# Encoder kernel: the split of weight unit 5 moved into the attention head loop, and the merged-tail handoff into GEMM 16 reordered and made finer

A Trainium2 kernel in raw Bass, reviewed for correctness before it was run.

## The reference

~~~python
import jax, jax.numpy as jnp
from jax import lax
import numpy as np
D_MODEL = 1024
BATCH = 1
SEQ = 512
DEPTH = 1
HEAD_DIM = 64
A_Q_HEADS = 6
A_KV_HEADS = 2
A_GROUPS = A_Q_HEADS // A_KV_HEADS
B_Q_HEADS = 6
B_KV_HEADS = 2
B_GROUPS = B_Q_HEADS // B_KV_HEADS
M_HEADS = 4
N_MEM = 256
GRID_W = 64
Q_BLOCK = 128
WINDOW = 128
ROPE_THETA = 10000.0
N_BRANCHES = 3
N_EXPERTS = 32
TOP_K = 4
D_EXPERT = D_MODEL
SWIGLU_ALPHA = 1.702
SWIGLU_LIMIT = 7.0
MOE_BLOCK = 128
EPS = 1e-6
A_Q = A_Q_HEADS * HEAD_DIM
A_KV = A_KV_HEADS * HEAD_DIM
B_Q = B_Q_HEADS * HEAD_DIM
B_KV = B_KV_HEADS * HEAD_DIM
M_Q = M_HEADS * HEAD_DIM
GATE_W = N_BRANCHES * D_MODEL
IN_WIDTH = A_Q + 2 * A_KV + B_Q + 2 * B_KV + M_Q + GATE_W
kernel_name = "hybrid_gated_gqa_window_memory_moe_encoder"
def rmsnorm(x, g):
    xf = x.astype(jnp.float32)
    y = xf * lax.rsqrt(jnp.mean(xf * xf, axis=-1, keepdims=True) + EPS)
    return (y * g.astype(jnp.float32)).astype(x.dtype)
def rope(x, pos):
    d = x.shape[-1]
    inv = ROPE_THETA ** (-jnp.arange(0, d, 2, dtype=jnp.float32) / d)
    ang = pos.astype(jnp.float32)[:, None] * inv[None, :]
    cos, sin = jnp.cos(ang), jnp.sin(ang)
    xf = x.astype(jnp.float32)
    x1, x2 = xf[..., : d // 2], xf[..., d // 2:]
    return jnp.concatenate([x1 * cos - x2 * sin, x2 * cos + x1 * sin], axis=-1).astype(x.dtype)
def axial_rope(x, rows, cols):
    half = x.shape[-1] // 2
    return jnp.concatenate([rope(x[..., :half], rows), rope(x[..., half:], cols)], axis=-1)
def heads_q(t, kv, g):
    b, s, _ = t.shape
    return t.reshape(b, s, kv, g, HEAD_DIM).transpose(0, 2, 3, 1, 4)
def heads_kv(t, kv):
    b, s, _ = t.shape
    return t.reshape(b, s, kv, HEAD_DIM).transpose(0, 2, 1, 3)
def merge_heads(o):
    b, kv, g, s, d = o.shape
    return o.transpose(0, 3, 1, 2, 4).reshape(b, s, kv * g * d)
def global_gqa(q, k, v):
    b, kv, g, s, d = q.shape
    nb = s // Q_BLOCK
    scale = d ** -0.5
    qb = jnp.moveaxis(q.reshape(b, kv, g, nb, Q_BLOCK, d), 3, 0)
    def block(qi):
        sc = jnp.einsum('bkgqd,bksd->bkgqs', qi, k).astype(jnp.float32) * scale
        p = jax.nn.softmax(sc, axis=-1).astype(v.dtype)
        return jnp.einsum('bkgqs,bksd->bkgqd', p, v)
    o = lax.map(block, qb)
    return jnp.moveaxis(o, 0, 3).reshape(b, kv, g, s, d)
def window_gqa_sink(q, k, v, sink):
    b, kv, g, s, d = q.shape
    nb = s // Q_BLOCK
    scale = d ** -0.5
    pad = ((0, 0), (0, 0), (Q_BLOCK, Q_BLOCK), (0, 0))
    kp = jnp.pad(k, pad).reshape(b, kv, nb + 2, Q_BLOCK, d)
    vp = jnp.pad(v, pad).reshape(b, kv, nb + 2, Q_BLOCK, d)
    band = lambda t: jnp.concatenate([t[:, :, :-2], t[:, :, 1:-1], t[:, :, 2:]], axis=3)
    kw, vw = band(kp), band(vp)
    qb = q.reshape(b, kv, g, nb, Q_BLOCK, d)
    sc = jnp.einsum('bkgnqd,bknsd->bkgnqs', qb, kw).astype(jnp.float32) * scale
    blk = jnp.arange(nb)[:, None, None] * Q_BLOCK
    qpos = blk + jnp.arange(Q_BLOCK)[None, :, None]
    kpos = blk - Q_BLOCK + jnp.arange(3 * Q_BLOCK)[None, None, :]
    valid = (jnp.abs(kpos - qpos) <= WINDOW) & (kpos >= 0) & (kpos < s)
    sc = jnp.where(valid, sc, jnp.finfo(jnp.float32).min)
    sink_col = jnp.broadcast_to(sink.astype(jnp.float32).reshape(1, kv, g, 1, 1, 1), sc.shape[:-1] + (1,))
    p = jax.nn.softmax(jnp.concatenate([sc, sink_col], axis=-1), axis=-1)[..., :-1]
    o = jnp.einsum('bkgnqs,bknsd->bkgnqd', p.astype(v.dtype), vw)
    return o.reshape(b, kv, g, s, d)
def memory_attention(q, km, vm):
    scale = q.shape[-1] ** -0.5
    sc = jnp.einsum('bhsd,bhnd->bhsn', q, km).astype(jnp.float32) * scale
    p = jax.nn.softmax(sc, axis=-1).astype(vm.dtype)
    return jnp.einsum('bhsn,bhnd->bhsd', p, vm)
def moe(h, w_router, b_router, w_gu, b_gu, w_down, b_down):
    bn, s, d = h.shape
    t = bn * s
    ht = h.reshape(t, d)
    logits = (ht @ w_router + b_router).astype(jnp.float32)
    top_v, top_i = lax.top_k(logits, TOP_K)
    gate = jax.nn.softmax(top_v, axis=-1)
    a = t * TOP_K
    flat_e = top_i.reshape(a)
    flat_tok = jnp.repeat(jnp.arange(t, dtype=jnp.int32), TOP_K)
    flat_w = gate.reshape(a)
    order = jnp.argsort(flat_e)
    se = flat_e[order]
    counts = jnp.bincount(flat_e, length=N_EXPERTS)
    padded = (counts + MOE_BLOCK - 1) // MOE_BLOCK * MOE_BLOCK
    start = jnp.cumsum(counts) - counts
    pend = jnp.cumsum(padded)
    pstart = pend - padded
    dest = pstart[se] + jnp.arange(a) - start[se]
    p_rows = a + N_EXPERTS * MOE_BLOCK
    nb = p_rows // MOE_BLOCK
    row_tok = jnp.zeros((p_rows,), jnp.int32).at[dest].set(flat_tok[order])
    row_w = jnp.zeros((p_rows,), jnp.float32).at[dest].set(flat_w[order])
    blk_e = jnp.minimum(jnp.searchsorted(pend, jnp.arange(nb) * MOE_BLOCK, side='right'), N_EXPERTS - 1)
    xs = ht[row_tok].reshape(nb, MOE_BLOCK, d)
    def expert_block(args):
        xb, e = args
        gu = xb @ w_gu[e] + b_gu[e]
        g = jnp.minimum(gu[:, :D_EXPERT], SWIGLU_LIMIT)
        lin = jnp.clip(gu[:, D_EXPERT:], -SWIGLU_LIMIT, SWIGLU_LIMIT)
        act = g * jax.nn.sigmoid(SWIGLU_ALPHA * g) * (lin + 1.0)
        return act @ w_down[e] + b_down[e]
    ys = lax.map(expert_block, (xs, blk_e)).reshape(p_rows, d)
    y = jax.ops.segment_sum(ys * row_w[:, None].astype(ys.dtype), row_tok, num_segments=t)
    return y.reshape(bn, s, d)
def setup_inputs(seed: int = 0) -> dict:
    key = jax.random.key(seed)
    ks = jax.random.split(key, 24)
    f32 = jnp.float32
    w = lambda k, shape, fan_in: jax.random.normal(k, shape, f32) * fan_in ** -0.5
    gain = lambda k, shape: 1.0 + 0.02 * jax.random.normal(k, shape, f32)
    small = lambda k, shape, sc: sc * jax.random.normal(k, shape, f32)
    L = DEPTH
    return {
        "x": jax.random.normal(ks[0], (BATCH, SEQ, D_MODEL), f32),
        "mem": jax.random.normal(ks[1], (BATCH, N_MEM, D_MODEL), f32),
        "norm_mix": gain(ks[2], (L, D_MODEL)),
        "w_in": w(ks[3], (L, D_MODEL, IN_WIDTH), D_MODEL),
        "q_norm_a": gain(ks[4], (L, HEAD_DIM)),
        "k_norm_a": gain(ks[5], (L, HEAD_DIM)),
        "sink_b": small(ks[6], (L, B_Q_HEADS), 0.5),
        "norm_mem": gain(ks[7], (L, D_MODEL)),
        "w_mem_kv": w(ks[8], (L, D_MODEL, 2 * M_Q), D_MODEL),
        "w_branch_a": w(ks[9], (L, A_Q, D_MODEL), A_Q),
        "w_branch_b": w(ks[10], (L, B_Q, D_MODEL), B_Q),
        "w_branch_m": w(ks[11], (L, M_Q, D_MODEL), M_Q),
        "w_out": w(ks[12], (L, D_MODEL, D_MODEL), D_MODEL),
        "norm_ffn": gain(ks[13], (L, D_MODEL)),
        "w_router": w(ks[14], (L, D_MODEL, N_EXPERTS), D_MODEL),
        "b_router": small(ks[15], (L, N_EXPERTS), 0.01),
        "w_gate_up": w(ks[16], (L, N_EXPERTS, D_MODEL, 2 * D_EXPERT), D_MODEL),
        "b_gate_up": small(ks[17], (L, N_EXPERTS, 2 * D_EXPERT), 0.02),
        "w_down": w(ks[18], (L, N_EXPERTS, D_EXPERT, D_MODEL), D_EXPERT),
        "b_down": small(ks[19], (L, N_EXPERTS, D_MODEL), 0.02),
        "norm_final": gain(ks[20], (D_MODEL,)),
    }
def reference(x, mem, norm_mix, w_in, q_norm_a, k_norm_a, sink_b, norm_mem, w_mem_kv,
              w_branch_a, w_branch_b, w_branch_m, w_out, norm_ffn, w_router, b_router,
              w_gate_up, b_gate_up, w_down, b_down, norm_final):
    bn, s, d = x.shape
    n_rows = s // GRID_W
    pos = jnp.arange(s, dtype=jnp.int32)
    rows = jnp.repeat(jnp.arange(n_rows, dtype=jnp.int32), GRID_W, total_repeat_length=s)
    cols = pos % GRID_W
    widths = [A_Q, A_KV, A_KV, B_Q, B_KV, B_KV, M_Q]
    cuts, acc = [], 0
    for wd in widths:
        acc += wd
        cuts.append(acc)
    for l in range(DEPTH):
        h = rmsnorm(x, norm_mix[l])
        proj = h @ w_in[l]
        q_a, k_a, v_a, q_b, k_b, v_b, q_m, gates = jnp.split(proj, cuts, axis=-1)
        q_a = axial_rope(rmsnorm(heads_q(q_a, A_KV_HEADS, A_GROUPS), q_norm_a[l]), rows, cols)
        k_a = axial_rope(rmsnorm(heads_kv(k_a, A_KV_HEADS), k_norm_a[l]), rows, cols)
        y_a = merge_heads(global_gqa(q_a, k_a, heads_kv(v_a, A_KV_HEADS)))
        q_b = rope(heads_q(q_b, B_KV_HEADS, B_GROUPS), pos)
        k_b = rope(heads_kv(k_b, B_KV_HEADS), pos)
        y_b = merge_heads(window_gqa_sink(q_b, k_b, heads_kv(v_b, B_KV_HEADS), sink_b[l]))
        kv_m = rmsnorm(mem, norm_mem[l]) @ w_mem_kv[l]
        k_m, v_m = jnp.split(kv_m, 2, axis=-1)
        o_m = memory_attention(heads_kv(q_m, M_HEADS), heads_kv(k_m, M_HEADS), heads_kv(v_m, M_HEADS))
        y_m = o_m.transpose(0, 2, 1, 3).reshape(bn, s, M_Q)
        g_a, g_b, g_m = jnp.split(jax.nn.sigmoid(gates), N_BRANCHES, axis=-1)
        merged = g_a * (y_a @ w_branch_a[l]) + g_b * (y_b @ w_branch_b[l]) + g_m * (y_m @ w_branch_m[l])
        x = x + merged @ w_out[l]
        x = x + moe(rmsnorm(x, norm_ffn[l]), w_router[l], b_router[l], w_gate_up[l], b_gate_up[l],
                    w_down[l], b_down[l])
    return rmsnorm(x, norm_final)
_drawn_inputs = setup_inputs
def setup_inputs(seed=0):
    import zlib
    import numpy as np
    out = dict(_drawn_inputs(seed))
    spreads = {}
    factors = {'norm_mix': 3.018,
     'q_norm_a': 6.422,
     'k_norm_a': 7.023,
     'sink_b': 61.576,
     'norm_mem': 5.471,
     'b_gate_up': 18.361,
     'b_down': 21.312,
     'norm_final': 8.678,
     'norm_ffn': 4.428,
     'b_router': 6.634}
    for name, (base, spread) in spreads.items():
        noise = np.random.default_rng([zlib.crc32(name.encode()), seed]).standard_normal(out[name].shape)
        drawn = base * np.exp(spread * noise) if base else spread * noise
        out[name] = __import__('jax').numpy.asarray(drawn.astype(out[name].dtype))
    for name, factor in factors.items():
        out[name] = (out[name] * factor).astype(out[name].dtype)
    return out
~~~

## The kernel before

This version passed the check below.

Parts that the change does not touch are left out, as marked.

~~~python
from contextlib import ExitStack
import numpy as np
import concourse.bass as bass
from concourse import mybir
ALU = mybir.AluOpType
ACT = mybir.ActivationFunctionType
AX_X = mybir.AxisListType.X
F32 = mybir.dt.float32
F32R = mybir.dt.float32r
BF16 = mybir.dt.bfloat16
I32 = mybir.dt.int32
U32 = mybir.dt.uint32
P = 128
D = 1024
SEQ = 512
TB = SEQ // P
KD = D // P
N_MEM = 256
MB = N_MEM // P
HD = 64
N_Q = 6
GROUPS = 3
M_HEADS = 4
GRID_W = 64
EPS = 1e-6
SCALE = HD ** -0.5
MASKED = -1e30
N_EXP = 32
TOP_K = 4
ALPHA = 1.702
LIMIT = 7.0
SLOTS = 96
MAX_JOBS = (SEQ * TOP_K + N_EXP * (SLOTS - 1)) // SLOTS + 1
MOST_BLOCKS = -(-SEQ // SLOTS)
MIN_PAIRS = SEQ * TOP_K // SLOTS // 2
NJ = MAX_JOBS + MAX_JOBS % 2 + 1
QA, KA, VA = 0, 384, 512
QB, KB, VB = 640, 1024, 1152
QM, GATES = 1280, 1536
COLS = 512
UNIT = KD * COLS
W_ROPE = 4 * TB * HD
CONST_W = 3 * P + 8 + 2 * P
# ... lines 44 to 78 left out
def encoder_kernel(nc, x, mem, norm_mix, w_in, q_norm_a, k_norm_a, sink_b, norm_mem, w_mem_kv,
# ... lines 80 to 82 left out
    with ctx:
        KIB = 1024
        base = -(-nc.sbuf_base // 32) * 32
        ctx.enter_context(nc.sbuf_tensor("whole_sbuf", [P, (nc.sbuf_usable_end - base - 64) // 4], F32))
        def sb(name, shape, dt, at):
            return nc.alloc_sbuf_tensor_at(name, shape, dt, offset=base + at)
        def sem(name):
            return ctx.enter_context(nc.semaphore(name))
# ... lines 91 to 102 left out
        h_hi = sb("h_hi", [P, KD, SEQ], F32R, 128 * KIB)
        h_lo = sb("h_lo", [P, KD, SEQ], F32R, 144 * KIB)
        mem_hi = sb("mem_hi", [P, KD, N_MEM], F32R, 160 * KIB)
        mem_lo = sb("mem_lo", [P, KD, N_MEM], F32R, 168 * KIB)
# ... lines 107 to 214 left out
        ps = ctx.enter_context(nc.psum_tensor("ps", [P, 8, 512], F32))
        h2_rows = nc.dram_tensor("h2_rows", (SEQ + SLOTS, D), F32).ap()
        x_rows = nc.dram_tensor("x_rows", (SEQ + SLOTS, D), F32).ap()
# ... lines 218 to 269 left out
        m_hi_done = sem("m_hi_done")
        m_lo_done = sem("m_lo_done")
        x2_done = sem("x2_done")
        sq2_done = sem("sq2_done")
# ... lines 274 to 343 left out
        UNITS = 18
        BANK = [0 if u == 3 else 4 * (u % 2) for u in range(18)]
        UNIT_K = [KD] * 4 + [KD, 3, KD, 3, KD, 2] * 2 + [KD, KD]
        UNIT_TB = [TB, TB, TB, MB] + [TB] * 14
        GEMMS = [0]
# ... lines 349 to 354 left out
        def halves(u):
            mid = (UNIT_K[u] + 1) // 2
            return ((0, mid), (mid, UNIT_K[u]))
        def split_high(act, u):
            if u >= 2:
                act.wait_ge(gemm_ps, GEMMS[u - 1])
            for a, b in halves(u):
                act.wait_ge(*((first_in, 16) if u == a == 0 else (raw_in[u % 2], RAW_BASE[u])))
                nc.scalar.activation(wh[u % 2][:, a * COLS:b * COLS], raw[u % 2][:, a * COLS:b * COLS],
                                     ACT.Copy).then_inc(wh_done, 1)
        def split_low(dve, u, parts=(0, 1)):
            for n in parts:
                a, b = halves(u)[n]
# ... lines 368 to 370 left out
        HEADS = [("a", GROUPS * g + j, g, j) for g in range(2) for j in range(GROUPS)]
        HEADS += [("m", m // 2 + GROUPS * (m % 2), m % 2, 6 + m // 2) for m in range(M_HEADS)]
        HEADS += [("b", GROUPS * g + j, g, GROUPS + j) for g in range(2) for j in range(GROUPS)]
        NH = len(HEADS)
        FIRST = {n: "amb".index(HEADS[n][0]) for n in range(NH) if n == 0 or HEADS[n][0] != HEADS[n - 1][0]}
        FIRST_B = M_HEADS + N_Q
        WIDTH = {"m": N_MEM, "a": SEQ, "b": 3 * P}
        PAIRS = (GROUPS, M_HEADS // 2, GROUPS)
        PREP_BANKS = [0, 4, 7, 11]
        PREP_LOW = [0, 4, 7, 11]
        PREP_HIGH = [0, 3, 5, 8]
        def window(qb):
            lo, hi = max(qb - 1, 0), min(qb + 2, TB)
            return lo, hi, lo - (qb - 1)
        wgu = w_gate_up[0].rearrange("e (k p) n -> e p k n", p=P)
        wdn = w_down[0].rearrange("e (k p) n -> e p k n", p=P)
        PARTS, HALF = 12, UNIT // 2
        RAW_SLOTS, SPLIT_SLOTS = 8, 6
        LEAD = 4
# ... lines 390 to 402 left out
        POOL_PARTS = (1, 5, 9)
        DVE_PARTS = tuple(p for p in range(PARTS) if p not in POOL_PARTS)
# ... lines 405 to 411 left out
        CHAIN, FIRST_CHAIN = 3, 1
        block = ctx.enter_context(nc.Block())
        @block.sync
        def _(sp):
# ... lines 416 to 418 left out
            def load_unit(u):
                if u >= 2:
                    sp.wait_ge(wl_done, 2 * (u - 1))
                for dst, src in unit_parts(u):
                    sp.dma_start(dst, src).then_inc(raw_in[u % 2], 16)
            mid = KD // 2
            sp.dma_start(kview(raw[0], KD, COLS)[:, 0:mid, :], w_in_k[:, 0:mid, 0:COLS]).then_inc(first_in, 16)
            sp.dma_start(kview(raw[0], KD, COLS)[:, mid:, :], w_in_k[:, mid:, 0:COLS]).then_inc(raw_in[0], 16)
            load_unit(1)
            for t in range(MB):
# ... lines 429 to 496 left out
        def _(act):
# ... lines 498 to 501 left out
            for k in range(KD):
                act.wait_ge(tr_ps, k + 1)
                nc.scalar.activation(h_hi[:, k, :], ps[:, k, :], ACT.Identity, scale=gains[:, k:k + 1]).then_inc(h_hi_done, 1)
            split_high(act, 0)
            for t in range(TB):
                act.wait_ge(x_in[t], 16)
                nc.scalar.activation(x_squares[:, t, :], x_sb[:, t, :], ACT.Square, accum_out=row_ss[:, t:t + 1]).then_inc(sq_done, 1)
            split_high(act, 1)
            act.wait_ge(mem_in, 16 * MB)
            for t in range(MB):
# ... lines 512 to 523 left out
            def take_proj(u, pieces, row=0):
                for t in range(UNIT_TB[u]):
                    if u == 0 and t == 2:
                        take_mem()
                    act.wait_ge(gemm_ps, GEMMS[u] + t + 1)
                    for dst, a, b in pieces(t):
                        src, n = ps[:, BANK[u] + t, a:b], b - a
                        if n == N_Q * HD:
                            dst = dst.rearrange("p (j g d) -> p g j d", g=2, d=HD)
                            src = src.rearrange("p (g j d) -> p g j d", g=2, d=HD)
                        ins = nc.scalar.activation(dst, src, ACT.Copy, scale=row_rstd[:, row + t:row + t + 1])
                    ins.then_inc(proj_done, 1)
            take_proj(0, lambda t: [(proj[:, t, QA:KA], 0, 384), (proj[:, t, KA:VA], 384, 512)])
            split_high(act, 2)
            act.wait_ge(ms_ready, 2)
            nc.scalar.activation(head_rt[:], head_ss[:], ACT.Sqrt).then_inc(rt_ready, 1)
            take_proj(1, lambda t: [(proj[:, t, VA:QB], 0, 128), (proj[:, t, QB:KB], 128, 512)])
            split_high(act, 3)
            take_proj(2, lambda t: [(proj[:, t, 2 * COLS:3 * COLS], 0, COLS)])
            split_high(act, 4)
            split_high(act, 5)
            def prepare(b):
                for j in range(PAIRS[b]):
                    act.wait_ge(qk_ps, PREP_BANKS[b] + j + 1)
                    nc.scalar.activation(q_t[0:HD, j, :], ps[0:HD, 4 + j, :], ACT.Copy).then_inc(qk_low, 1)
                act.wait_ge(qk_ps, PREP_BANKS[b + 1])
                nc.scalar.activation(k_t[:], ps[:, 4 + PAIRS[b], :], ACT.Copy).then_inc(qk_low, 1)
            def exps(n):
                kind = HEADS[n][0]
                w = WIDTH[kind]
                for half in range(2):
                    act.wait_ge(max_ready, 2 * n + half + 1)
                    for qb in range(2 * half, 2 * half + 2):
                        if n:
                            act.wait_ge(pt_ps, TB * (n - 1) + qb + 1)
                        nc.scalar.activation(probs[:, qb, 0:w], ps[:, qb, 0:w], ACT.Exp, bias=neg_max[:, n % 2, qb:qb + 1],
                                             scale=SCALE, accum_out=row_sum[:, n % 2, qb:qb + 1]).then_inc(exp_done, 1)
                    if kind == "b":
                        h, qs = HEADS[n][1], slice(2 * half, 2 * half + 2)
                        nc.scalar.activation(sink_exp[:, n % 2, qs], neg_max[:, n % 2, qs], ACT.Exp,
                                             bias=sinks[:, h:h + 1]).then_inc(sink_done, 1)
            def take_probs_t(n):
# ... lines 566 to 568 left out
                for qb in range(TB):
                    act.wait_ge(pt_ps, TB * n + qb + 1)
                    lo, hi = window(qb)[:2] if kind == "b" else (0, WIDTH[kind] // P)
                    nc.scalar.activation(probs_t[:, lo:hi, qb * P:(qb + 1) * P],
                                         ps[:, 4 + qb % 2, 0:(hi - lo) * P].rearrange("p (c q) -> p c q", q=P),
                                         ACT.Copy).then_inc(pt_done, 1)
            def take_y(n):
# ... lines 576 to 578 left out
                                     ACT.Copy).then_inc(y_done, 1)
            act.wait_ge(q_zero, 1)
            prepare(0)
            act.wait_ge(gemm_ps, GEMMS[4])
            take_proj(3, lambda t: [(kv_mem[:, t, :], 0, COLS)], row=TB)
            exps(0)
            for n in range(NH):
                take_probs_t(n)
                if n + 1 in FIRST:
                    take_y(n)
                    act.wait_ge(score_ps, TB * (n + 1))
                    prepare(FIRST[n + 1])
                    exps(n + 1)
                elif n + 1 < NH:
                    exps(n + 1)
                    take_y(n)
                else:
                    take_y(n)
            act.wait_ge(y_done, NH)
            nc.scalar.activation(y_hi[:], y_t[:], ACT.Copy).then_inc(y_hi_done, 1)
            def take_merged(ks):
                for k in ks:
                    act.wait_ge(mt_ps, k + 1)
                    nc.scalar.activation(h_hi[:, k, :], ps[:, k, :], ACT.Copy).then_inc(m_hi_done, 1)
            for i in range(6):
                g = 4 + 2 * i
                for t in range(TB):
                    act.wait_ge(gemm_ps, GEMMS[g] + t + 1)
                    if i:
                        act.wait_ge(gated_done, TB * (i - 1) + t + 1)
                    nc.scalar.activation(gate_sb[:, t, :], ps[:, t, :], ACT.Sigmoid, scale=row_rstd[:, t:t + 1]).then_inc(gate_done, 1)
                if i == 5:
                    take_merged(range(KD // 2))
                split_high(act, g + 2)
                split_high(act, g + 3)
            take_merged(range(KD // 2, KD))
            def moe_high(i, m):
                wait_raw(act, i, m)
# ... lines 617 to 687 left out
        def _(pool):
# ... lines 689 to 705 left out
            to_parts(slice(0, 96))
            for lo in (32, 64):
                take_off(slice(lo, lo + 32))
                to_parts(slice(lo, lo + 32))
            take_off(slice(64, 96))
            to_parts(slice(64, 96))
            nc.gpsimd.memset(q_t[:], 0.0).then_inc(q_zero, 1)
            def gather(n, s):
                nc.gpsimd.indirect_dma_start(out=xg[s][:], out_offset=None, in_=h2_rows,
                                             in_offset=bass.IndirectOffsetOnAxis(ap=slot_row[:, s:s + 1], axis=0)).then_inc(xg_in[s], 16)
            def mark(marks):
# ... lines 717 to 730 left out
            with pool.Fori(0, n_pairs) as i:
                for b in range(2):
# ... lines 733 to 743 left out
                    nc.gpsimd.indirect_dma_start(out=x_rows, out_offset=bass.IndirectOffsetOnAxis(ap=slot_row[:, b:b + 1], axis=0),
                                                 in_=y_sb[:], in_offset=None, compute_op=ALU.add).then_inc(added, 16)
            pool.wait_ge(added, n_pairs * 32 + 16)
            for s in range(2):
                pool.wait_ge(xg_in[s], n_pairs * 16 + 16 * (1 - s))
        @block.vector
        def _(dve):
# ... lines 751 to 754 left out
            for k in range(KD):
                dve.wait_ge(h_hi_done, k + 1)
                nc.vector.scalar_tensor_tensor(out=h_lo[:, k, :], in0=ps[:, k, :], scalar=gains[:, k:k + 1],
                                               in1=h_hi[:, k, :].bitcast(F32), op0=ALU.mult, op1=ALU.subtract).then_inc(h_lo_done, 1)
            split_low(dve, 0)
            split_low(dve, 1)
            dve.wait_ge(sq_done, TB + MB)
            nc.vector.tensor_scalar(row_ms[:, 0:6], row_ss[:, 0:6], 1.0 / D, EPS, ALU.mult, ALU.add).then_inc(ms_ready, 1)
            dve.wait_ge(rt_ready, 1)
            nc.vector.reciprocal(row_rstd[:, 0:6], row_rt[:, 0:6]).then_inc(rstd_ready, 1)
            for q in range(KD // 2):
# ... lines 766 to 770 left out
                ins.then_inc(h_lo_done, 1)
            split_low(dve, 2)
            dve.wait_ge(rope_in, 16 * 10)
            dve.wait_ge(proj_done, TB)
# ... lines 775 to 787 left out
            def rotate(t, c0, table, by_cos, by_sin, groups):
# ... lines 789 to 791 left out
                                                 table[:, 0, t, :].rearrange("p (h d) -> p h d", h=1).to_broadcast([P, 8, HD]), ALU.mult))
                for s in range(2):
                    o = by_sin[:].rearrange("p (h g s w) -> p h g s w", g=groups, s=2, w=w)[:, :, :, s, :]
                    a = v.rearrange("p (h g s w) -> p h g s w", g=groups, s=2, w=w)[:, :, :, 1 - s, :]
                    m = table[:, 1, t, :].rearrange("p (h g s w) -> p h g s w", h=1, g=groups, s=2, w=w)[:, :, :, s, :]
                    step.inc(nc.vector.tensor_tensor(o, a, m.to_broadcast([P, 8, groups, w]), ALU.mult))
                dve.wait_ge(dve_chain, step.n)
                total = nc.vector.tensor_tensor(v, by_cos[:], by_sin[:], ALU.add)
                if table is rope_b and t == TB - 1:
                    total.then_inc(rope_done, 1)
                else:
                    step.link(total)
            for t in range(TB):
                rotate(t, QA, rope_sb, rope_cos, rope_sin, 2)
            nc.vector.tensor_scalar(sinks8[:], sinks[:].rearrange("p (h a) -> p h a", a=1).to_broadcast([P, N_Q, TB]), 1.0 / SCALE, None,
                                    ALU.mult).then_inc(rope_done, 1)
            split_low(dve, 3)
            split_low(dve, 4)
            split_low(dve, 5)
            def prepare(b):
                for j in range(PAIRS[b]):
                    dve.wait_ge(qk_ps, PREP_BANKS[b] + j + 1)
                    nc.vector.tensor_copy(q_t[HD:P, GROUPS + j, :], ps[HD:P, 4 + j, :]).then_inc(qk_high, 1)
            def maxima(n, half):
                kind, h = HEADS[n][:2]
                qs = slice(2 * half, 2 * half + 2)
                dve.wait_ge(score_ps, TB * n + 2 * half + 2)
                m = head_max[:, n % 2, qs]
                step.link(nc.vector.tensor_reduce(m, ps[:, qs, 0:WIDTH[kind]], AX_X, ALU.max))
                if kind == "b":
                    step.link(nc.vector.tensor_tensor(m, m, sinks8[:, h, qs], ALU.max))
                nc.vector.tensor_scalar(neg_max[:, n % 2, qs], m, -SCALE, None, ALU.mult).then_inc(max_ready, 1)
            def normalise(n, half):
                kind = HEADS[n][0]
                qs = slice(2 * half, 2 * half + 2)
                total = row_sum[:, n % 2, qs]
                dve.wait_ge(exp_done, TB * n + 2 * half + 2)
# ... lines 829 to 832 left out
                for qb in range(2 * half, 2 * half + 2):
                    p = probs[:, qb, 0:WIDTH[kind]]
                    nc.vector.tensor_scalar(p, p, row_inv[:, n % 2, qb:qb + 1], None, ALU.mult).then_inc(probs_ready, 1)
            dve.wait_ge(q_zero, 1)
            for n in range(NH):
                if n in FIRST:
                    if n:
                        dve.wait_ge(score_ps, TB * n)
                    prepare(FIRST[n])
                for half in range(2):
                    maxima(n, half)
                for half in range(2):
                    normalise(n, half)
                if n < TB:
                    dve.wait_ge(proj_done, 3 * TB)
                    if n == 0:
                        dve.wait_ge(rope_b_in, 16)
                    rotate(n, QB, rope_b, rope_b_cos, rope_b_sin, 1)
            dve.wait_ge(y_hi_done, 1)
            nc.vector.tensor_tensor(y_lo[:], y_t[:], y_hi[:].bitcast(F32), ALU.subtract).then_inc(y_lo_done, 1)
            dve.wait_ge(y_lo_done, 1)
            def take_merged(ks):
                for k in ks:
                    dve.wait_ge(m_hi_done, k + 1)
                    nc.vector.tensor_tensor(h_lo[:, k, :], ps[:, k, :], h_hi[:, k, :].bitcast(F32), ALU.subtract).then_inc(m_lo_done, 1)
            for i in range(6):
                half, branch = i // 3, i % 3
                if i == 5:
                    take_merged(range(KD // 2))
                    split_low(dve, 16, (0,))
                else:
                    split_low(dve, 6 + 2 * i)
                for t in range(TB):
                    dve.wait_ge(gemm_ps, GEMMS[5 + 2 * i] + t + 1)
                    dve.wait_ge(gate_done, TB * i + t + 1)
                    m = merged[:, t, half * COLS:(half + 1) * COLS]
                    if branch == 0:
                        nc.vector.tensor_tensor(m, ps[:, 4 + t, :], gate_sb[:, t, :], ALU.mult).then_inc(gated_done, 1)
                        continue
                    adds = TB * (2 * half + branch - 1) + t
                    if adds:
                        dve.wait_ge(merge_done, adds)
                    nc.vector.tensor_tensor(gated[:, t % 2, :], ps[:, 4 + t, :], gate_sb[:, t, :], ALU.mult).then_inc(gated_done, 1)
                    dve.wait_ge(gated_done, TB * i + t + 1)
                    nc.vector.tensor_tensor(m, m, gated[:, t % 2, :], ALU.add).then_inc(merge_done, 1)
                if i == 5:
                    split_low(dve, 16, (1,))
                split_low(dve, 7 + 2 * i)
            take_merged(range(KD // 2, KD))
            def moe_low(i, m):
                dve.wait_ge(wh_done, i * (2 * PARTS) + (W1 + m + 1))
                nc.vector.tensor_tensor(half_of(wl, m, SPLIT_SLOTS), half_of(raw, m, RAW_SLOTS),
                                        half_of(wh, m, SPLIT_SLOTS).bitcast(F32), ALU.subtract).then_inc(wl_done, 1)
            def add_x(n, t):
                dve.wait_ge(gemm_ps, GEMMS[16 + n] + t + 1)
                v = x2[:, t, n * COLS:(n + 1) * COLS]
                nc.vector.tensor_tensor(v, v, ps[:, 4 * n + t, :], ALU.add).then_inc(x2_done, 1)
            def norm_h2(t):
                dve.wait_ge(sq2_done, t + 1)
                nc.vector.tensor_scalar(row_ms[:, t:t + 1], row_ss[:, t:t + 1], 1.0 / D, EPS, ALU.mult, ALU.add).then_inc(ms2_ready, 1)
                dve.wait_ge(rt2_ready, t + 1)
                step.link(nc.vector.reciprocal(row_rstd[:, t:t + 1], row_rt[:, t:t + 1]))
                nc.vector.scalar_tensor_tensor(out=h2[:, t, :], in0=x2[:, t, :], scalar=row_rstd[:, t:t + 1], in1=ffn_gain[:],
                                               op0=ALU.mult, op1=ALU.mult).then_inc(h2_done, 1)
            def take_h2(t):
                dve.wait_ge(h2t_ps, t + 1)
                if t:
                    dve.wait_ge(lt_ps, t)
                nc.vector.tensor_copy(h2_t[:, 4:8, :], ps[:, 1, :].rearrange("p (k m) -> p k m", k=4)).then_inc(h2t_d, 1)
            def add_router_bias(t):
                dve.wait_ge(lt_ps, t + 1)
                nc.vector.tensor_scalar(logits_t[:, t, :], ps[0:N_EXP, 4 + t, 0:P], router_b[:, 0:1], None, ALU.add).then_inc(lt_sb, 1)
            def take_top(t):
                dve.wait_ge(lg_ps, t + 1)
                step.link(nc.vector.tensor_copy(logits[:, t, :], ps[:, 4 + t, P:P + N_EXP]))
                step.link(nc.vector.max(top_v[:, t, :], logits[:, t, :]))
                step.inc(nc.vector.max_index(top_i[:, t, :], top_v[:, t, :], logits[:, t, :]))
                nc.vector.tensor_scalar(top_neg[:, t:t + 1], top_v[:, t, 0:1], -1.0, None, ALU.mult).then_inc(top_ready, 1)
            experts = counter[:, 0:N_EXP].rearrange("p (e k) -> p e k", k=1).to_broadcast([P, N_EXP, TOP_K])
            def choose(t):
# ... lines 913 to 925 left out
            def first_slots():
                dve.wait_ge(dve_chain, step.n)
                for t in range(TB):
                    nc.vector.tensor_scalar(slot_hot[:, t, :], counter[:, 0:SLOTS], place[:, t, 0:1], None, ALU.is_equal)
                nc.vector.tensor_copy(slot_rhs[:, :, 2:3], route_gate[:, :, 0:1]).then_inc(slot_hot_ready, 1)
            def take_slots(n, s, chain):
# ... lines 932 to 963 left out
            for m in range(MOST_BLOCKS):
                step.inc(nc.vector.tensor_scalar(count_gt[:, m, :], ps[:, 0, P:P + N_EXP], float(SLOTS * m), None, ALU.is_gt))
            dve.wait_ge(dve_chain, step.n)
            step.link(nc.vector.tensor_reduce(blocks[:], count_gt[:].rearrange("p m e -> p e m"), AX_X, ALU.add))
            step.link(nc.vector.tensor_scalar(blocks[:, 0:1], blocks[:, 0:1], 1.0, None, ALU.max))
            for g in range(3):
                step.inc(nc.vector.tensor_tensor_scan(blocks_end[:, g, :], ones[:, 0:N_EXP], blocks[:], 0.0, ALU.mult, ALU.add))
# ... lines 971 to 978 left out
            step.link(nc.vector.scalar_tensor_tensor(out=place[:], in0=place[:], scalar=1.0, in1=chosen[:], op0=ALU.add, op1=ALU.mult))
            nc.vector.tensor_scalar(place[:], place[:], -1.0, None, ALU.add).then_inc(place_ready, 1)
            dve.wait_ge(place_ready, 1)
            for t in range(TB):
                step.inc(nc.vector.tensor_scalar(top_e[:, t, :], top_e[:, t, :], top_inv[:, t:t + 1], None, ALU.mult))
            dve.wait_ge(dve_chain, step.n)
            for t in range(TB):
# ... lines 986 to 1010 left out
            def make_slots(n, s):
                for t in range(TB):
                    nc.vector.tensor_scalar(slot_hot[:, t, :], counter[:, 0:SLOTS], place_job[:, t, bass.ds(n, 1)], None, ALU.is_equal)
                nc.vector.tensor_copy(expert_b[:, s, :], job_hot_b[:, bass.ds(n, 1)].to_broadcast([96, SLOTS]))
                nc.vector.tensor_copy(slot_rhs[:, :, 2:3], gate_job[:, :, bass.ds(n, 1)]).then_inc(slot_hot_ready, 1)
            def low_t(dst, hi, h, done, ready, value):
                dve.wait_ge(ready, value)
                nc.vector.tensor_tensor(dst[:, 4 * h:4 * h + 4, :], ps[:, 7 - h, 0:4 * SLOTS].rearrange("p (k m) -> p k m", k=4),
                                        hi[:, 4 * h:4 * h + 4, :].bitcast(F32), ALU.subtract).then_inc(done, 1)
            dve.wait_ge(table_ready, 1)
            for h in range(2):
                low_t(xt_lo, xt_hi, h, xt_lo_done, xt_hi_done, h + 1)
            n_pairs = dve.value_load(job_table[0:1, 1, 0:1], min_val=MIN_PAIRS, max_val=NJ // 2)
            with dve.Fori(0, n_pairs) as i:
                for b in range(2):
                    j = i * 2 + b
                    for p in range(PARTS):
                        h = p // 6
                        if p == 2 or p == 6:
                            dve.wait_ge(gemm_ps, j * PARTS + (G1 + p))
                            nc.vector.tensor_scalar(g_sb[:], ps[0:SLOTS, 2 * h, :], LIMIT, None, ALU.min).then_inc(g_ready, 1)
                        if p == 4 or p == 8:
                            h = p // 8
# ... lines 1034 to 1056 left out
                            else:
                                dve.wait_ge(moe_chain, j * CHAIN + (FIRST_CHAIN + 3))
                        if p >= 10:
                            low_t(xt_lo, xt_hi, p - 10, xt_lo_done, xt_hi_done, j * 2 + (3 + p - 10))
            dve.wait_ge(fgain_in, 16)
            for t in range(TB):
                dve.wait_ge(fsq_done, t + 1)
                nc.vector.tensor_scalar(f_ms[:, t:t + 1], f_ss[:, t:t + 1], 1.0 / D, EPS, ALU.mult, ALU.add).then_inc(fms_ready, 1)
                dve.wait_ge(frt_ready, t + 1)
                step.link(nc.vector.reciprocal(f_rstd[:, t:t + 1], f_rt[:, t:t + 1]))
                nc.vector.scalar_tensor_tensor(out=xf[:, t, :], in0=xf[:, t, :], scalar=f_rstd[:, t:t + 1], in1=final_gain[:],
                                               op0=ALU.mult, op1=ALU.mult).then_inc(out_ready, 1)
        @block.tensor
        def _(pe):
            def three(bank, hi, lo, w_hi, w_lo, start, stop):
                nc.tensor.matmul(bank, hi, w_hi, start=start, stop=False)
                nc.tensor.matmul(bank, hi, w_lo, start=False, stop=False)
                return nc.tensor.matmul(bank, lo, w_hi, start=False, stop=stop)
            def gemm(u, hi, lo, free, ks=None):
                n_k = UNIT_K[u]
                ks = ks or range(n_k)
                mid = halves(u)[0][1]
                h_w, l_w = kview(wh[u % 2], n_k, COLS), kview(wl[u % 2], n_k, COLS)
                for t in range(UNIT_TB[u]):
                    free(t)
                    for k in ks:
                        if t == 0 and k in (0, mid):
                            pe.wait_ge(wl_done, 2 * u + (2 if k else 1))
                        m = slice(t * P, (t + 1) * P)
                        last = three(ps[:, BANK[u] + t, :], hi[:, k, m], lo[:, k, m], h_w[:, k, :], l_w[:, k, :], k == 0, k == n_k - 1)
                    if ks[-1] == n_k - 1:
                        last.then_inc(gemm_ps, 1)
            def turn(bank, col, src):
                n = src.shape[0]
                return nc.tensor.transpose(ps[0:src.shape[1], bank, col:col + n], src, ident[0:n, 0:n])
            pe.wait_ge(ident_in, 16)
            pe.wait_ge(gains_in, 32)
            turn(0, 0, gain_rows[:]).then_inc(tr_ps_gain, 1)
            pe.wait_ge(gains_ready, 1)
            for t in range(TB):
                pe.wait_ge(x_in[t], 16)
                for k in range(KD):
                    last = turn(k, t * P, x_sb[:, t, k * P:(k + 1) * P])
                    if t == TB - 1:
                        last.then_inc(tr_ps, 1)
            gemm(0, h_hi, h_lo, lambda t: pe.wait_ge(h_lo_done, KD))
            pe.wait_ge(mem_in, 16 * MB)
            for k in range(KD):
                for t in range(MB):
                    last = turn(4 + k // 2, (k % 2) * N_MEM + t * P, mem_sb[:, t, k * P:(k + 1) * P])
                if k % 2:
                    last.then_inc(tr_ps, 1)
            gemm(1, h_hi, h_lo, lambda t: pe.wait_ge(h_lo_done, KD + t + 1))
            gemm(2, h_hi, h_lo, lambda t: pe.wait_ge(proj_done, t + 1))
            def prepare(n):
                b = FIRST[n]
# ... lines 1113 to 1115 left out
                else:
                    pe.wait_ge(pt_done, TB * n)
                    pe.wait_ge(y_done, n)
                    pe.wait_ge(rope_done, 2)
                q0, k0 = ((QA, KA), (QM, None), (QB, KB))[b]
                for j in range(PAIRS[b]):
                    for t in range(TB):
                        last = turn(4 + j, t * P, proj[:, t, q0 + j * P:q0 + (j + 1) * P])
                    last.then_inc(qk_ps, 1)
                for c in range(4):
                    src = kv_mem[:, c % 2, (c // 2) * P:(c // 2 + 1) * P] if k0 is None else proj[:, c, k0:k0 + P]
                    last = turn(4 + PAIRS[b], c * P, src)
                last.then_inc(qk_ps, 1)
            def scores(n, qb):
                kind, q, _, chunk = HEADS[n]
                if n in FIRST and qb == 0:
                    pe.wait_ge(qk_low, PREP_LOW[FIRST[n] + 1])
                    pe.wait_ge(qk_high, PREP_HIGH[FIRST[n] + 1])
                if n == 0 and qb < MB:
                    pe.wait_ge(proj_done, 3 * TB + qb + 1)
                if n == FIRST_B and qb == 0:
                    pe.wait_ge(ones_ready, 1)
                    pe.wait_ge(band_in, 32)
# ... lines 1139 to 1141 left out
                if kind == "b":
                    lo, hi, off = window(qb)
                    nc.tensor.matmul(ps[:, qb, off * P:(off + hi - lo) * P], q_b, k_t[:, lo * P:hi * P],
                                     start=True, stop=False, skip_group_check=True)
                    nc.tensor.matmul(ps[:, qb, 0:P], ident_b[:], band[:, 0 if qb else 2, :],
# ... lines 1147 to 1153 left out
            def turn_probs(n, qb):
                kind = HEADS[n][0]
                pe.wait_ge(probs_ready, TB * n + qb + 1)
                if qb >= 2 or n:
                    pe.wait_ge(pt_done, TB * n + qb - 1)
                lo, hi, off = window(qb) if kind == "b" else (0, WIDTH[kind] // P, 0)
                for c in range(hi - lo):
                    last = turn(4 + qb % 2, c * P, probs[:, qb, (off + c) * P:(off + c + 1) * P])
                last.then_inc(pt_ps, 1)
            def times_v(n):
# ... lines 1164 to 1171 left out
                for qb in range(TB):
                    pe.wait_ge(pt_done, TB * n + qb + 1)
                    lo, hi = window(qb)[:2] if kind == "b" else (0, len(v))
                    for c in range(lo, hi):
                        last = nc.tensor.matmul(ps[:, 6 + n % 2, qb * P:(qb + 1) * P], v[c], probs_t[:, c, qb * P:(qb + 1) * P],
                                                start=c == lo, stop=c == hi - 1)
                last.then_inc(y_ps, 1)
            prepare(0)
            gemm(3, mem_hi, mem_lo, lambda t: pe.wait_ge(proj_done, 2 * TB + t + 1))
            for qb in range(TB):
                scores(0, qb)
            for n in range(NH):
                for qb in range(TB):
                    if n + 1 < NH and n + 1 not in FIRST:
                        scores(n + 1, qb)
                    turn_probs(n, qb)
                times_v(n)
                if n + 1 in FIRST:
                    prepare(n + 1)
                    for qb in range(TB):
                        scores(n + 1, qb)
            def turn_merged(ks, free):
                if ks[0]:
                    pe.wait_ge(merge_done, 4 * TB)
                for k in ks:
                    free(k)
                    for t in range(TB):
                        last = turn(k, t * P, merged[:, t, k * P:(k + 1) * P])
                    last.then_inc(mt_ps, 1)
            for i in range(6):
                def gate_bank(t):
                    if i == 0:
                        pe.wait_ge(exp_done, TB * NH)
                    else:
                        pe.wait_ge(gate_done, TB * (i - 1) + t + 1)
                def branch_bank(t):
                    if i == 0:
                        pe.wait_ge(y_lo_done, 1)
                    else:
                        pe.wait_ge(gated_done, TB * (i - 1) + t + 1)
                gemm(4 + 2 * i, h_hi, h_lo, gate_bank)
                if i == 5:
                    pe.wait_ge(merge_done, 2 * TB)
                    turn_merged(range(KD // 2), lambda k: pe.wait_ge(gate_done, 5 * TB + k + 1))
                k0 = (0, 3, 6)[i % 3]
                gemm(5 + 2 * i, y_hi[:, k0:, :], y_lo[:, k0:, :], branch_bank)
            mid = KD // 2
            gemm(16, h_hi, h_lo, lambda t: pe.wait_ge(m_lo_done, mid), range(mid))
            turn_merged(range(mid, KD), lambda k: None)
            gemm(16, h_hi, h_lo, lambda t: pe.wait_ge(m_lo_done, KD), range(mid, KD))
            def turn_h2(t):
                pe.wait_ge(h2_done, t + 1)
                if t:
                    pe.wait_ge(h2t_a, t)
                    pe.wait_ge(h2t_d, t)
                for k in range(KD):
                    last = turn(k // 4, (k % 4) * P, h2[:, t, k * P:(k + 1) * P])
                last.then_inc(h2t_ps, 1)
            def route(t):
                pe.wait_ge(router_in, 64)
                pe.wait_ge(h2t_a, t + 1)
                pe.wait_ge(h2t_d, t + 1)
                for k in range(KD):
                    last = nc.tensor.matmul(ps[0:N_EXP, 4 + t, 0:P], router_w[:, k, :], h2_t[:, k, :], start=k == 0, stop=k == KD - 1)
                last.then_inc(lt_ps, 1)
            def turn_logits(t):
                pe.wait_ge(lt_sb, t + 1)
                turn(4 + t, P, logits_t[:, t, :]).then_inc(lg_ps, 1)
            def router_between(t):
                if t == 2:
                    turn_h2(0)
                if t == 3:
                    route(0)
                    turn_h2(1)
            gemm(17, h_hi, h_lo, router_between)
            turn_logits(0)
            for t in range(1, TB):
# ... lines 1249 to 1292 left out
            with pe.Fori(0, n_pairs) as i:
                for b in range(2):
# ... lines 1295 to 1300 left out
                    for p in range(PARTS):
# ... lines 1302 to 1313 left out
                        else:
# ... lines 1315 to 1321 left out
                            for k in range(2):
                                kk = 4 * (c - 4) + 2 * f + k
                                for n in range(2):
                                    w = slice(k * D + n * COLS, k * D + (n + 1) * COLS)
                                    last = three(ps[0:SLOTS, 4 + n, :], at_hi[:, kk, :], at_lo[:, kk, :], h_w[:, w], l_w[:, w], False, kk == KD - 1)
                                if p == 9 and k == 0:
                                    turn_act(1)
                            last.then_inc(gemm_ps, 1)
# ... lines 1330 to 1339 left out
_INS = ["x", "mem", "norm_mix", "w_in", "q_norm_a", "k_norm_a", "sink_b", "norm_mem", "w_mem_kv", "w_branch_a", "w_branch_b",
        "w_branch_m", "w_out", "norm_ffn", "w_router", "b_router", "w_gate_up", "b_gate_up", "w_down", "b_down", "norm_final"]
def kernel(**inputs):
# ... lines 1343 to 1347 left out
    for name, a in [(n, inputs[n]) for n in _INS] + [("fixed", fixed), ("rope", rope)]:
        a = np.ascontiguousarray(a)
        arrays[f"in_{name}"] = a
        args.append(nc.dram_tensor(f"in_{name}", a.shape, mybir.dt.from_np(a.dtype), kind="ExternalInput").ap())
    out = nc.dram_tensor("out_x", (1, SEQ, D), F32, kind="ExternalOutput").ap()
# ... lines 1353 to 1356 left out
~~~

## The change

The change takes the high/low split of weight unit 5 off the path before the first attention head. ScalarE and VectorE can then start `prepare(0)` sooner and do the split after head 1, well before GEMM 5 needs it. At the end of the merge phase, VectorE produces the last four `h_lo` chunks before it splits unit 17. TensorE starts the second half of GEMM 16 chunk by chunk, through a new `ready(k)` hook, instead of waiting for all eight chunks.

~~~diff
--- before.py
+++ after.py
@@ -540,9 +540,8 @@
             take_proj(1, lambda t: [(proj[:, t, VA:QB], 0, 128), (proj[:, t, QB:KB], 128, 512)])
             split_high(act, 3)
             take_proj(2, lambda t: [(proj[:, t, 2 * COLS:3 * COLS], 0, COLS)])
             split_high(act, 4)
-            split_high(act, 5)
             def prepare(b):
                 for j in range(PAIRS[b]):
                     act.wait_ge(qk_ps, PREP_BANKS[b] + j + 1)
                     nc.scalar.activation(q_t[0:HD, j, :], ps[0:HD, 4 + j, :], ACT.Copy).then_inc(qk_low, 1)
@@ -593,8 +592,10 @@
                     exps(n + 1)
                     take_y(n)
                 else:
                     take_y(n)
+                if n == 1:
+                    split_high(act, 5)
             act.wait_ge(y_done, NH)
             nc.scalar.activation(y_hi[:], y_t[:], ACT.Copy).then_inc(y_hi_done, 1)
             def take_merged(ks):
                 for k in ks:
@@ -806,9 +807,8 @@
             nc.vector.tensor_scalar(sinks8[:], sinks[:].rearrange("p (h a) -> p h a", a=1).to_broadcast([P, N_Q, TB]), 1.0 / SCALE, None,
                                     ALU.mult).then_inc(rope_done, 1)
             split_low(dve, 3)
             split_low(dve, 4)
-            split_low(dve, 5)
             def prepare(b):
                 for j in range(PAIRS[b]):
                     dve.wait_ge(qk_ps, PREP_BANKS[b] + j + 1)
                     nc.vector.tensor_copy(q_t[HD:P, GROUPS + j, :], ps[HD:P, 4 + j, :]).then_inc(qk_high, 1)
@@ -847,8 +847,10 @@
                     dve.wait_ge(proj_done, 3 * TB)
                     if n == 0:
                         dve.wait_ge(rope_b_in, 16)
                     rotate(n, QB, rope_b, rope_b_cos, rope_b_sin, 1)
+                if n == 1:
+                    split_low(dve, 5)
             dve.wait_ge(y_hi_done, 1)
             nc.vector.tensor_tensor(y_lo[:], y_t[:], y_hi[:].bitcast(F32), ALU.subtract).then_inc(y_lo_done, 1)
             dve.wait_ge(y_lo_done, 1)
             def take_merged(ks):
@@ -876,10 +878,10 @@
                     dve.wait_ge(gated_done, TB * i + t + 1)
                     nc.vector.tensor_tensor(m, m, gated[:, t % 2, :], ALU.add).then_inc(merge_done, 1)
                 if i == 5:
                     split_low(dve, 16, (1,))
+                    take_merged(range(KD // 2, KD))
                 split_low(dve, 7 + 2 * i)
-            take_merged(range(KD // 2, KD))
             def moe_low(i, m):
                 dve.wait_ge(wh_done, i * (2 * PARTS) + (W1 + m + 1))
                 nc.vector.tensor_tensor(half_of(wl, m, SPLIT_SLOTS), half_of(raw, m, RAW_SLOTS),
                                         half_of(wh, m, SPLIT_SLOTS).bitcast(F32), ALU.subtract).then_inc(wl_done, 1)
@@ -1071,16 +1073,18 @@
             def three(bank, hi, lo, w_hi, w_lo, start, stop):
                 nc.tensor.matmul(bank, hi, w_hi, start=start, stop=False)
                 nc.tensor.matmul(bank, hi, w_lo, start=False, stop=False)
                 return nc.tensor.matmul(bank, lo, w_hi, start=False, stop=stop)
-            def gemm(u, hi, lo, free, ks=None):
+            def gemm(u, hi, lo, free, ks=None, ready=None):
                 n_k = UNIT_K[u]
                 ks = ks or range(n_k)
                 mid = halves(u)[0][1]
                 h_w, l_w = kview(wh[u % 2], n_k, COLS), kview(wl[u % 2], n_k, COLS)
                 for t in range(UNIT_TB[u]):
                     free(t)
                     for k in ks:
+                        if t == 0 and ready:
+                            ready(k)
                         if t == 0 and k in (0, mid):
                             pe.wait_ge(wl_done, 2 * u + (2 if k else 1))
                         m = slice(t * P, (t + 1) * P)
                         last = three(ps[:, BANK[u] + t, :], hi[:, k, m], lo[:, k, m], h_w[:, k, :], l_w[:, k, :], k == 0, k == n_k - 1)
@@ -1217,9 +1221,9 @@
                 gemm(5 + 2 * i, y_hi[:, k0:, :], y_lo[:, k0:, :], branch_bank)
             mid = KD // 2
             gemm(16, h_hi, h_lo, lambda t: pe.wait_ge(m_lo_done, mid), range(mid))
             turn_merged(range(mid, KD), lambda k: None)
-            gemm(16, h_hi, h_lo, lambda t: pe.wait_ge(m_lo_done, KD), range(mid, KD))
+            gemm(16, h_hi, h_lo, lambda t: None, range(mid, KD), lambda k: pe.wait_ge(m_lo_done, k + 1))
             def turn_h2(t):
                 pe.wait_ge(h2_done, t + 1)
                 if t:
                     pe.wait_ge(h2t_a, t)
~~~

## The check

The check is the build for the chip, then a run in the instruction-level simulator with its race detector on. The run must end, and the outputs must be finite and agree with the reference within bounds. The ways it can end:

A. it passes
B. a data race: two accesses to the same memory (SBUF, PSUM or DRAM) that nothing orders, a PSUM bank conflict among them
C. a semaphore race: a wait that different increments can meet, or an increment or clear that is not ordered with a wait and can change what the wait sees
D. deadlock or hang: instructions wait on each other for ever, whether the build finds the cycle, the simulator stops, or the run times out
E. NaN or inf turns up in an output or on the way
F. wrong values: finite, but they differ from the reference by more than the check allows
G. a read of memory that was never written or still holds another tile's data, or an access out of bounds
H. the build refuses the kernel: no space, an operand or instruction that the hardware rules do not allow, or a check of the builder such as low-precision accumulation
I. the chip stops the program with an error

## The review, before the run

**Unit 5 split against the head pipeline (least trusted).** ScalarE and VectorE each run their queue in strict program order (the Trainium skill, "PSUM — Partial Sum Buffer"). The position of the moved calls relative to other waits therefore matters.

ScalarE in iteration `n = 1` runs `take_probs_t(1)`. Since 2 is not in `FIRST` (6 "a", 4 "m" and 6 "b" heads give keys 0, 6, 10), it then runs `exps(2)`, `take_y(1)` and finally `split_high(act, 5)`. ScalarE works one head ahead here.

VectorE in iteration `n = 1` runs `maxima(1, 0..1)`, `normalise(1, 0..1)`, `rotate(1, ...)`, then `split_low(dve, 5)`. Only afterwards, in iteration 2, does it reach `maxima(2, 0)`.

The counts are as follows.
- `exps(2)` begins with `act.wait_ge(max_ready, 2 * n + half + 1)`, which is 5. Each `maxima` call adds one, so after heads 0 and 1 the value is 4. The fifth comes from `maxima(2, 0)`, behind `split_low(dve, 5)`.
- `split_low(dve, 5)` computes `raw - wh`. Its body is partly omitted, but it must wait for the matching `wh_done`; `moe_low` shows the same pattern. Units 0 to 4 give 10 increments, so the first half of unit 5 needs 11. That increment comes from `split_high(act, 5)`, behind `exps(2)`.

So ScalarE waits for `max_ready` 5 from VectorE, and VectorE waits for `wh_done` 11 from ScalarE. No other visible code increments either semaphore. TensorE can finish `times_v(1)`, but head 2 never gets its exponentials, so `turn_probs(2, 0)` cannot proceed. No other engine can break the cycle. In the earlier version both splits came before the head loop, so it did not exist.

**Sync queue.** `load_unit(7)` waits for `wl_done` 12, which now arrives only after head 1. If the `rope_b` load stands behind it in the omitted code, VectorE would stop even earlier, at `dve.wait_ge(rope_b_in, 16)`. That is also a hang.

**Earlier start of `prepare(0)`.** `split_high(act, 5)` used to make ScalarE wait for GEMM 3 (`GEMMS[4]` = 14) first. Now `q_t` and `k_t` may be written while GEMM 3 runs. Its PSUM banks are 0 and 1, while `prepare(0)` reads banks 4 to 7, so no bank is shared. `kv_mem` is still protected by `act.wait_ge(gemm_ps, GEMMS[4])`. An overlap of `k_t` with `mem_hi` or `mem_lo` cannot be excluded from the visible lines, but the explicit wait placed after `prepare(0)` suggests there is none.

**Reuse of `wh[1]` and `wl[1]`.** GEMM 3 is their last reader, and `split_high` still waits for `GEMMS[4]`. The split order on both engines is still 0 to 17, so cumulative counts keep their meaning. Safe.

**`take_merged(4..7)` before `split_low(dve, 17)`.** ScalarE performs `split_high(17)` before its own `take_merged(4..7)`, and that split needs only GEMM 15 and the load of unit 17. TensorE's `turn_merged(4..7)` needs `merge_done` 16 and the first half of GEMM 16, which needs `wl_done` 33. `split_low(dve, 16, (1,))` still precedes the moved call and supplies 34. There is no cycle here.

**`ready(k)` in GEMM 16.** `m_lo_done` rises once per chunk in order 0 to 7, so `k + 1` is the right value, and `t == 0` visits k = 4 to 7. By its end the count is 8, so later row blocks and GEMM 17's reuse of banks 4 to 7 are ordered behind VectorE's reads. `m_lo_done` for a chunk also implies `m_hi_done`. Safe.

**Numerics, shapes, dtypes.** No operand or formula changes; only positions and one wait granularity do.

Chances: A 3%, B 2%, C 0.5%, D 93%, E 0.3%, F 0.4%, G 0.4%, H 0.3%, I 0.1%.

Forecast: D

## The result

The version deadlocked.

~~~text
DeadlockException: Deadlock detected!
simulate(): machine quiescent with 25 timeline(s) still parked — deadlock:
  core 0 I-1604: parked on SemWait { wait: SyncWait { sync_type: semaphore, id: 137, ant_name: Some("wh_done"), wait_mode: sem_ge_imm, wait_value: Some(38), wait_reg: None }, receive_overhead_ns: 35 }
  core 0 I-1606: parked on DeviceAcquire { device: Engine { engine: Pool, component: WAIT_STAGE }, role: OTHER, parts: DeviceParts { mask: 65535, mode: 0 } }
  core 0 I-1608: parked on DeviceAcquire { device: Engine { engine: Pool, component: WAIT_STAGE }, role: OTHER, parts: DeviceParts { mask: 65535, mode: 0 } }
  core 0 I-1610: parked on DeviceAcquire { device: Engine { engine: Pool, component: WAIT_STAGE }, role: OTHER, parts: DeviceParts { mask: 65535, mode: 0 } }
  core 0 I-1613: parked on DeviceAcquire { device: Engine { engine: Pool, component: WAIT_STAGE }, role: OTHER, parts: DeviceParts { mask: 65535, mode: 0 } }
  core 0 I-1883: parked on SemWait { wait: SyncWait { sync_type: semaphore, id: 137, ant_name: Some("wh_done"), wait_mode: sem_ge_imm, wait_value: Some(11), wait_reg: None }, receive_overhead_ns: 7 }
  core 0 I-1885: parked on DeviceAcquire { device: Engine { engine: DVE, component: WAIT_STAGE }, role: OTHER, parts: DeviceParts { mask: 65535, mode: 0 } }
  core 0 I-1887: parked on DeviceAcquire { device: Engine { engine: DVE, component: WAIT_STAGE }, role: OTHER, parts: DeviceParts { mask: 65535, mode: 0 } }
  core 0 I-1889: parked on DeviceAcquire { device: Engine { engine: DVE, component: WAIT_STAGE }, role: OTHER, parts: DeviceParts { mask: 65535, mode: 0 } }
  core 0 I-1891: parked on DeviceAcquire { device: Engine { engine: DVE, component: WAIT_STAGE }, role: OTHER, parts: DeviceParts { mask: 65535, mode: 0 } }
  core 0 I-1893: parked on DeviceAcquire { device: Engine { engine: DVE, component: WAIT_STAGE }, role: OTHER, parts: DeviceParts { mask: 65535, mode: 0 } }
  core 0 I-1895: parked on DeviceAcquire { device: Engine { engine: DVE, component: WAIT_STAGE }, role: OTHER, parts: DeviceParts { mask: 65535, mode: 0 } }
  core 0 I-1897: parked on DeviceAcquire { device: Engine { engine: DVE, component: WAIT_STAGE }, role: OTHER, parts: DeviceParts { mask: 65535, mode: 0 } }
  core 0 I-1898: parked on DeviceAcquire { device: Engine { engine: DVE, component: WAIT_STAGE }, role: OTHER, parts: DeviceParts { mask: 65535, mode: 0 } }
  core 0 I-1905: parked on DeviceAcquire { device: Engine { engine: DVE, component: ISSUE_QUEUE }, role: OTHER, parts: DevicePa
~~~

## The repair

A later version passed the same check. Against the failing version:

~~~diff
--- before.py
+++ after.py
@@ -842,19 +842,19 @@
                 for half in range(2):
                     maxima(n, half)
                 for half in range(2):
                     normalise(n, half)
                 if n < TB:
                     dve.wait_ge(proj_done, 3 * TB)
                     if n == 0:
                         dve.wait_ge(rope_b_in, 16)
                     rotate(n, QB, rope_b, rope_b_cos, rope_b_sin, 1)
-                if n == 1:
+                if n == 2:
                     split_low(dve, 5)
             dve.wait_ge(y_hi_done, 1)
             nc.vector.tensor_tensor(y_lo[:], y_t[:], y_hi[:].bitcast(F32), ALU.subtract).then_inc(y_lo_done, 1)
             dve.wait_ge(y_lo_done, 1)
             def take_merged(ks):
                 for k in ks:
                     dve.wait_ge(m_hi_done, k + 1)
                     nc.vector.tensor_tensor(h_lo[:, k, :], ps[:, k, :], h_hi[:, k, :].bitcast(F32), ALU.subtract).then_inc(m_lo_done, 1)
             for i in range(6):
~~~

## Why

**The fault.** The change put both halves of the unit 5 split under `if n == 1:`, one in ScalarE's head loop and one in VectorE's. The two loops do not do the same work in the same trip. ScalarE's trip `n` runs `exps(n + 1)`, while VectorE's trip `n` runs `maxima(n, half)` and `normalise(n, half)`.

In code order, ScalarE's trip `n = 1` reads:
1. `take_probs_t(1)`
2. `exps(2)`, since 2 is not a key of `FIRST` (0, 6, 10)
3. `take_y(1)`
4. `split_high(act, 5)`

VectorE reads:
1. `maxima` and `normalise` of head 1, then `rotate(1, ...)`
2. `split_low(dve, 5)`, at the end of trip 1
3. `maxima(2, 0)`, at the start of trip 2

The waiter on ScalarE is step 2 and what it holds back is step 4. The waiter on VectorE is step 2 and what it holds back is step 3.

`exps(2)` opens with `act.wait_ge(max_ready, 2 * n + half + 1)`, which is 5. Each `maxima` call adds one, and heads 0 and 1 give 4. The fifth can come only from `maxima(2, 0)`, behind VectorE's `split_low(dve, 5)`.

`split_low(dve, 5)` waits for the high parts. Units 0 to 4 each add two to `wh_done`, which makes 10, so its first half needs 11. The eleventh comes from `split_high(act, 5)`, behind ScalarE's `exps(2)`. Each engine waits for something the other has queued behind its own wait.

**The tool's message.** I-1883 is parked on `wh_done` with `wait_value: Some(11)`, and the entries after it are parked on VectorE's `WAIT_STAGE` or, the last one printed, its `ISSUE_QUEUE`. That is the VectorE side of the cycle. I-1604, on `wh_done` 38 with GPSIMD entries parked behind it, is a consequence. The 18 units end at 36, and 38 fits the second part of the expert weights, which GPSIMD handles.

**The repair.** One line changes: `if n == 1:` becomes `if n == 2:` on VectorE. `split_high(act, 5)` stays at the end of ScalarE's trip 1.

`maxima(2, 0)` and `maxima(2, 1)` now precede the split and raise `max_ready` to 5 and 6. `exps(2)` runs and brings `exp_done` to 12, the last value `normalise(2, half)` needs. ScalarE goes on through `take_y(1)` to `split_high(act, 5)`, which brings `wh_done` to 11 and then 12. VectorE's split can then go ahead. In ScalarE's queue the split stands after head 2's exponentials, and in VectorE's it now stands after the wait for them. This removes the cycle; no wait was weakened or dropped, and the run with it passed.

**Lines with no part in it.** The earlier `take_merged(range(KD // 2, KD))`, the `ready` hook in `gemm` and the finer `m_lo_done` wait in GEMM 16 are all unchanged in the version that passed.

**Not settled.** The printed list is cut off before any entry that shows ScalarE parked on `max_ready`, so that side rests on the code. The wait inside `split_low` is in lines left out, though the value 11 matches the count. No run shows whether the move saves time.

## On a chip

It would hang on a chip as well: the two waits have no other source of increments in the code shown, and the Trainium skill ("PSUM — Partial Sum Buffer") states that the ScalarE and VectorE queues are strictly first in, first out. "Debugging Trainium Hangs" in the Trainium skill lists an unsatisfiable set of semaphore waits as a cause of a hang, which ends in an execute timeout (`NRT_TIMEOUT`, or status 1204). No chip run is shown.

## The review in hindsight

The review forecast D and named the cycle that occurred. The deciding step was noticing "ScalarE works one head ahead here" and then counting both semaphores: `max_ready` 5 against 4 available, `wh_done` 11 against 10. The tool's `wait_value: Some(11)` on `wh_done` is exactly the second count. The review inferred the wait inside the omitted body of `split_low` from the pattern in `moe_low`, and the run confirmed it.

Its second path, a stop at `dve.wait_ge(rope_b_in, 16)`, was put conditionally, and the run decided against it. VectorE was parked on `wh_done` 11, which stands after that wait in its queue, so the `rope_b` load had arrived. The points it closed as safe around `take_merged`, `ready(k)` and GEMM 16 stand, since the version that passed keeps those lines.

## What to carry to other kernels

When paired work of a producer engine and a consumer engine moves into their loops, the same trip number need not mean the same point in the pipeline. If one engine runs a stage ahead, write out both queues around the new position with real semaphore values. Then check that the consumer's half, which waits for the producer's, does not stand in front of an increment that the producer engine needs before it reaches its own half. A position that suits the producer may need a later trip on the consumer.
